# A change to a kernel

A Trainium2 kernel in raw Bass. Each change is traced through the code before it is run; then its result is given, and at the end why.

## The inputs

From the reference program:

~~~python
D_MODEL = 1024
BATCH = 1
SEQ = 1024
DEPTH = 1
DEC_BATCH = 8
DEC_SEQ = 16
PAST_LEN = 256
CHUNK = 64
D_RNN = D_MODEL
RNN_HEADS = 16
RNN_HEAD_DIM = D_RNN // RNN_HEADS
CONV_WIDTH = 4
RG_C = 8.0
D_SGU = D_MODEL
SGU_HEADS = 8
SGU_HEAD_DIM = D_SGU // SGU_HEADS
SGU_CHUNK = 128
D_FF = 2816
D_IN = 2 * D_RNN + 2 * D_SGU + 2 * D_MODEL
N_MOD = 9
EPS = 1e-6
kernel_name = 'hybrid_rglru_sgu_stream_step'
_drawn_inputs = setup_inputs
def setup_inputs(seed: int = 0) -> dict:
    key = jax.random.key(seed)
    ks = iter(jax.random.split(key, 48))
    def nrm(shape, scale):
        return jax.random.normal(next(ks), shape, jnp.float32) * scale
    L, D = DEPTH, D_MODEL
    inp = {}
    inp['x_prompt'] = nrm((BATCH, SEQ, D), 1.0)
    inp['x_sample'] = nrm((DEC_BATCH, DEC_SEQ, D), 1.0)
    inp['cache_conv'] = nrm((L, DEC_BATCH, CONV_WIDTH - 1, D_RNN), 1.0)
    inp['state_rglru'] = nrm((L, DEC_BATCH, D_RNN), 0.5)
    inp['c_prompt'] = nrm((BATCH, D), 1.0)
    inp['c_sample'] = nrm((DEC_BATCH, D), 1.0)
    inp['w_ada_final'] = nrm((D, 2 * D), 0.5 * D ** -0.5)
    inp['b_ada_final'] = nrm((2 * D,), 0.01)
    inp['g_final'] = 1.0 + nrm((D,), 0.02)
    inp['w_ada'] = nrm((L, D, N_MOD * D), 0.5 * D ** -0.5)
    inp['b_ada'] = nrm((L, N_MOD * D), 0.01)
    inp['g_ffn1'] = 1.0 + nrm((L, D), 0.02)
    inp['w_ffn1_gate'] = nrm((L, D, D_FF), D ** -0.5)
    inp['w_ffn1_up'] = nrm((L, D, D_FF), D ** -0.5)
    inp['w_ffn1_down'] = nrm((L, D_FF, D), D_FF ** -0.5)
    inp['g_mix'] = 1.0 + nrm((L, D), 0.02)
    inp['w_in'] = nrm((L, D, D_IN), D ** -0.5)
    inp['w_conv'] = nrm((L, CONV_WIDTH, D_RNN), CONV_WIDTH ** -0.5)
    inp['b_conv'] = nrm((L, D_RNN), 0.01)
    inp['w_rg_a'] = nrm((L, RNN_HEADS, RNN_HEAD_DIM, RNN_HEAD_DIM), RNN_HEAD_DIM ** -0.5)
    inp['b_rg_a'] = nrm((L, D_RNN), 0.01)
    inp['w_rg_x'] = nrm((L, RNN_HEADS, RNN_HEAD_DIM, RNN_HEAD_DIM), RNN_HEAD_DIM ** -0.5)
    inp['b_rg_x'] = nrm((L, D_RNN), 0.01)
    a_c = jax.random.uniform(next(ks), (L, D_RNN), jnp.float32, minval=0.9, maxval=0.999)
    s = a_c ** (1.0 / RG_C)
    inp['rg_lambda'] = jnp.log(s) - jnp.log1p(-s)
    inp['ln_v_g'] = 1.0 + nrm((L, D_SGU), 0.02)
    inp['ln_v_b'] = nrm((L, D_SGU), 0.01)
    inp['w_spatial'] = nrm((L, SGU_HEADS, SGU_CHUNK, SGU_CHUNK), SGU_CHUNK ** -0.5)
    inp['b_spatial'] = 1.0 + nrm((L, SGU_HEADS, SGU_CHUNK), 0.02)
    inp['w_out'] = nrm((L, D, D), D ** -0.5)
    inp['g_ffn2'] = 1.0 + nrm((L, D), 0.02)
    inp['w_ffn2_gate'] = nrm((L, D, D_FF), D ** -0.5)
    inp['w_ffn2_up'] = nrm((L, D, D_FF), D ** -0.5)
    inp['w_ffn2_down'] = nrm((L, D_FF, D), D_FF ** -0.5)
    return inp
def setup_inputs(seed=0):
    import zlib
    import numpy as np
    out = dict(_drawn_inputs(seed))
    spreads = {}
    factors = {'b_ada_final': 4.344,
     'g_final': 27.879,
     'g_ffn1': 8.0,
     'b_rg_a': 31.585,
     'b_rg_x': 8.0,
     'ln_v_g': 23.375,
     'ln_v_b': 45.931,
     'b_spatial': 198.806,
     'g_ffn2': 23.647}
    for name, (base, spread) in spreads.items():
        noise = np.random.default_rng([zlib.crc32(name.encode()), seed]).standard_normal(out[name].shape)
        drawn = base * np.exp(spread * noise) if base else spread * noise
        out[name] = __import__('jax').numpy.asarray(drawn.astype(out[name].dtype))
    for name, factor in factors.items():
        out[name] = (out[name] * factor).astype(out[name].dtype)
    return out
~~~

## The kernel

This version passes the check below. Parts that the changes do not touch are left out, as marked.

~~~python
import numpy as np
import concourse.bass as bass
from concourse import mybir
F32 = mybir.dt.float32
F32R = mybir.dt.float32r
ALU = mybir.AluOpType
ACT = mybir.ActivationFunctionType
ds = bass.ds
P = 128
D = 1024
KT = D // P
SEQ = 1024
NS, LS = 8, 16
NSEQ = 1 + NS
TOK = SEQ + NS * LS
CH = 384
NCH = TOK // CH
PC2 = SEQ - 2 * CH
NT = TOK // P
WS_AFTER = NT + 4
SPATIAL = -(-NT // 2)
S_BANKS = (6, 7, 0, 1, 2)
DFF = 2816
NF = DFF // P
GROUPS = NF // 2
TAPS = 4
HIST = TAPS - 1
EPS = 1e-6
FIRST = 3
FIRST_HALVES = [(1, 0), (1, 1), (0, 0), (0, 1), (2, 0), (2, 1)]
LATER = 11 - FIRST
UNIT = D
RING = 6
NADA = 11 * KT
HALF = D // 2
TAIL = NSEQ + HIST * NSEQ
U_FFN1 = 0
U_V = U_FFN1 + 6 * GROUPS
U_MIX = U_V + 8
U_OUT = U_MIX + 6 * KT
U_FFN2 = U_OUT + 8
U_END = U_FFN2 + 6 * GROUPS
SHIFT1, SCALE1, GATE1, SHIFTM, SCALEM, GATEM, SHIFT2, SCALE2, GATE2, SHIFTF, SCALEF = range(11)
V_G1, V_GM, V_G2, V_GF, V_BCONV, V_WCONV, V_BA, V_BX, V_LAM = 0, 8, 16, 24, 32, 40, 72, 80, 88
NVEC = 96
XW_IN = 2 * NT
XW_FFN1 = XW_IN + 24 * GROUPS
XW_OUT = XW_FFN1 + 24
XW_FFN2 = XW_OUT + 24 * GROUPS
def build(nc, ins, outs):
    cursor = [1152]
    def at(name, shape, dtype=F32, offset=None):
        size = 4 * int(np.prod(shape[1:]))
        if offset is None:
            offset = cursor[0]
            cursor[0] += -(-size // 32) * 32
        return nc.alloc_sbuf_tensor_at(name, shape, dtype, offset=offset, align_bytes=32)
# ... lines 58 to 64 left out
    blk = at("blk", [P, 3])
    epst = at("epst", [P, 8])
    tails = at("tails", [P, KT, TAIL])
    mv = at("mv", [P, NT, 2])
    vstd = at("vstd", [P, NT + 1])
    bnst = at("bnst", [P, NT, 2, 6])
    raw = at("raw", [P, 2, UNIT])
# ... lines 72 to 102 left out
    def over_ring(name, shape):
        offset = first[0]
        first[0] += 4 * int(np.prod(shape[1:]))
        assert first[0] <= xn_at
        return at(name, shape, offset=offset)
# ... lines 108 to 141 left out
    bank = [nc.alloc_psum_tensor(f"bank{i}", [P, 512], F32) for i in range(8)]
    x_dram = nc.dram_tensor("x_dram", [P, KT, TOK], F32).ap()
    vn_dram = nc.dram_tensor("vn_dram", [NT, P, D], F32).ap()
    merged_dram = nc.dram_tensor("merged_dram", [KT, P, TOK], F32).ap()
    rg_dram = nc.dram_tensor("rg_dram", [KT, P, 2 * P], F32).ap()
    def sem(name):
        return nc.alloc_semaphore(name)
# ... lines 149 to 189 left out
    act_evicted = sem("act_evicted")
    vstd_ready = sem("vstd_ready")
    ws_hi_ready = sem("ws_hi_ready")
    xc_hi_ready = sem("xc_hi_ready")
# ... lines 194 to 213 left out
    v_stats = sem("v_stats")
    v_moments = sem("v_moments")
    v_rstd = sem("v_rstd")
    v_centred = sem("v_centred")
# ... lines 218 to 240 left out
    def samples(ap):
        return ap.rearrange("p (b l) -> p b l", b=NS)
    def per_sample(v, k):
        return ada[:, v * KT + k, 1:NSEQ].unsqueeze(2).broadcast_to([P, NS, LS])
    def prompt_scalar(v, k):
        return ada[:, v * KT + k, 0:1]
    def split_hi(act, n, par, slot):
        act.wait_ge(raw_loaded[par], raw_count(n, par))
        nc.scalar.activation(w_hi[:, slot, :], raw[:, par, :], ACT.Copy).then_inc(w_hi_ready, 1)
    def split_lo(dve, n, par, slot):
        dve.wait_ge(w_hi_ready, n + 1)
        nc.vector.tensor_tensor(w_lo[:, slot, :], raw[:, par, :], w_hi[:, slot, :].bitcast(F32),
                                ALU.subtract).then_inc(w_lo_ready, 1)
    def raw_count(n, par):
        if isinstance(n, int):
            return 16 * (n // 2 + 1)
        return n * 8 + (16 - 8 * par)
    def product(pe, out, hi, lo, mov_hi, mov_lo, first, last):
        nc.tensor.matmul(out, hi, mov_hi, start=first, stop=False, skip_group_check=True)
        nc.tensor.matmul(out, hi, mov_lo, start=False, stop=False, skip_group_check=True)
        return nc.tensor.matmul(out, lo, mov_hi, start=False, stop=last, skip_group_check=True)
    def squares_order(i):
        if i == 2:
            return ([(c, k) for k in range(KT - 2) for c in range(NCH)]
                    + [(c, k) for c in range(NCH) for k in (KT - 2, KT - 1)])
        return [(c, k) for c in range(NCH) for k in range(KT)]
    def added(i, pos):
        return i * NCH * (KT - 1) + sum(k > 0 for _, k in squares_order(i)[:pos])
    def residual_written(i, c, k):
        if i == 0:
            return 6 * (c + 1)
        if i == 2:
            if k >= KT - 2:
                return XW_OUT - 6 + 2 * c + k % 2 + 1
            return XW_FFN1 + 6 * (k // 2) + 3 * (k % 2) + c + 1
        return (XW_FFN1 if i == 1 else XW_FFN2) - KT * (NCH - c) + k + 1
    def columns(w, col, width=P):
        return w.rearrange("(k p) n -> p k n", p=P)[:, :, ds(col, width)]
    def add_squares(pool, i):
        for pos, (c, k) in enumerate(squares_order(i)):
            if k == 0:
                continue
            pool.wait_ge(squared, i * NCH * KT + pos + 1)
            if added(i, pos):
                pool.wait_ge(acc_added, added(i, pos))
            nc.gpsimd.tensor_tensor(acc[:, c, :], acc[:, c, :], sq[:, pos % 3, :], ALU.add).then_inc(acc_added, 1)
    def tile_rows(sp, t):
        rows = ins["x_prompt"].rearrange("b (n s) d -> s (b n) d", s=P)
        prompt = min(3 * t + 3, NT - 1)
        sp.dma_start(xrow[:, 3 * t:prompt, :], rows[:, 3 * t:prompt, :]).then_inc(x_loaded[t], 16)
        if prompt < 3 * t + 3:
            sp.dma_start(xrow[:, NT - 1, :], ins["x_sample"].rearrange("b s d -> (b s) d")).then_inc(x_loaded[t], 16)
    def xr_samples(t):
        return t[:, HIST + SEQ:HIST + SEQ + NS * (HIST + LS)].rearrange("p (b l) -> p b l", b=NS)
    block = nc.Block()
    with block:
        @block.sync
        def _(sp):
            def unit(n, par, src, dst=None):
                if not isinstance(n, int) or n >= 2:
                    sp.wait_ge(w_lo_ready, n - 1)
                dst = raw[:, par, :] if dst is None else dst
                sp.dma_start(dst, src).then_inc(raw_loaded[par], 16)
            def wide(par):
                return raw[:, par, :].rearrange("p (k n) -> p k n", k=KT)
# ... lines 306 to 310 left out
            def ada_half(n):
                v, half = FIRST_HALVES[n]
                if n >= 4:
                    sp.wait_ge(ada_mm, n - 3)
                sp.dma_start(w_ada_sb[:, n % 4], columns(w_ada, v * D + half * HALF, HALF))\
                  .then_inc(ada_loaded[n % 4], 16)
            sp.wait_ge(x_loaded[1], 16)
# ... lines 318 to 336 left out
                    def units(*qs):
                        for q in qs:
                            f = (q // 2) % 2 if q < 4 else q - 4
                            if q >= 4:
                                unit(n + q, f, down[ds(col + f * P, P), :])
                            else:
                                unit(n + q, q % 2, columns((gate, up)[q % 2], col + f * P), wide(q % 2))
                    def pieces(*rs):
                        if ada_cols is None:
                            return
                        w, first, c0 = ada_cols
                        for r in rs:
                            sp.wait_ge(piece_lo_ready, g * 8 + r + 1)
                            src = w.rearrange("(k p) n -> p k n", p=P)[:, 2 * (r % 4):2 * (r % 4) + 2,
                                                                      ds((g - first) * D + c0 + (r // 4) * HALF, HALF)]
                            sp.dma_start(ada_raw[:, :].rearrange("p (k n) -> p k n", k=2), src)\
                              .then_inc(piece_loaded, 16)
                    return units, pieces
                def ahead(g, ada_cols=None):
                    units, _ = group(g + 1)
                    _, pieces = group(g, ada_cols)
                    pieces(0, 1)
                    units(0, 1)
                    pieces(2, 3, 4, 5)
                    units(2, 3)
                    pieces(6, 7)
                    units(4, 5)
# ... lines 364 to 377 left out
            for q in range(8):
                half, kp = divmod(q, 4)
                unit(U_V + q, q % 2, w_v[:, 2 * kp:2 * kp + 2, 3 * D + half * HALF:3 * D + (half + 1) * HALF],
                     raw[:, q % 2, :].rearrange("p (k n) -> p k n", k=2))
                if q == 5:
# ... lines 383 to 399 left out
            def mix_units(j):
                n = U_MIX + j * 6
                for q, sec in ((0, 0), (1, 1), (2, 2)):
                    unit(n + q, q % 2, columns(w_in, sec * D + j * P), wide(q % 2))
                if not isinstance(j, int) or j > 0:
                    sp.wait_ge(vn_lo_ready, j)
                sp.dma_start(v_in[:, :].rearrange("p (t c) -> p t c", t=NT),
                             vn_dram.rearrange("t p n -> p t n")[:, :, ds(j * P, P)]).then_inc(v_loaded, 16)
                unit(n + 3, 1, rg_dram.rearrange("k p n -> (k p) n")[ds(j * P, P), :], raw[:, 1, 0:2 * P])
                for q, sec in ((4, 4), (5, 5)):
                    unit(n + q, q % 2, columns(w_in, sec * D + j * P), wide(q % 2))
            def store_merged(j):
                sp.wait_ge(merged_ready, j + 1)
                sp.dma_start(merged_dram.rearrange("k p n -> (k p) n")[ds(j * P, P), :],
                             merged[:, :]).then_inc(spilled, 16)
# ... lines 415 to 419 left out
            def store_vn(b):
                sp.wait_ge(vn_ready, 3 * b + 3)
                sp.dma_start(vn_dram.rearrange("t p n -> p t n")[:, 3 * b:3 * b + 3, :], v_all[:, 3 * b:3 * b + 3, :])\
                  .then_inc(vn_stored[b], 16)
# ... lines 424 to 469 left out
        def _(pool):
            nc.gpsimd.memset(ident[:, :], 0.0).then_inc(const_step, 1)
            nc.gpsimd.memset(ones[:, :], 1.0).then_inc(const_step, 1)
            nc.gpsimd.memset(epst[:, 0:1], EPS).then_inc(const_step, 1)
            pool.wait_ge(const_step, 3)
            nc.gpsimd.affine_select(out=ident[:, :], in_=ident[:, :], compare_op=ALU.not_equal, fill=1.0,
# ... lines 476 to 490 left out
        def _(act):
# ... lines 492 to 509 left out
            def squares(i, lo, hi):
                for pos, (c, k) in list(enumerate(squares_order(i)))[lo:hi]:
                    act.wait_ge(x_written, residual_written(i, c, k))
                    if pos >= 3 and k > 0 and added(i, pos - 2) > 0:
                        act.wait_ge(acc_added, added(i, pos - 2))
                    dst = sq[:, pos % 3, :] if k > 0 else acc[:, c, :]
                    nc.scalar.activation(dst, x[:, k, c * CH:(c + 1) * CH], ACT.Square).then_inc(squared, 1)
            def root(i, c):
                act.wait_ge(sumsq_mm, i * NCH + c + 1)
                nc.scalar.activation(acc[:, c, :], bank[6 + c % 2][:, 0:CH], ACT.Sqrt,
                                     scale=1.0 / D, bias=epst[:, 0:1]).then_inc(std_ready, 1)
            def modulate(i, c, v_shift, v_scale, final=False, blocks=range(KT)):
                if final and c > 0:
                    act.wait_ge(y_turned, 6 * c)
                width = CH if c < NCH - 1 else PC2
                for k in blocks:
# ... lines 526 to 528 left out
                    op = nc.scalar.activation(dst, tbuf[:, k % 2, 0:width], ACT.Identity,
                                              scale=prompt_scalar(v_scale, k), bias=prompt_scalar(v_shift, k))
                    if final:
                        op.then_inc(xf_ready, 1)
# ... lines 533 to 539 left out
            def norm_in_tail(i, v_shift, v_scale, final=False):
                squares(i, 0, KT)
                squares(i, KT, 2 * KT)
                root(i, 0)
                modulate(i, 0, v_shift, v_scale, final)
                root(i, 1)
                squares(i, 2 * KT, 3 * KT)
                modulate(i, 1, v_shift, v_scale, final)
                root(i, 2)
                modulate(i, 2, v_shift, v_scale, final)
            def out_rows(c):
                for s in range(NCH):
                    t = NCH * c + s
                    act.wait_ge(y_turned, 2 * t + 1)
                    if t >= 2:
                        act.wait_ge(y_stored[t % 2], 16 * (t // 2))
                    nc.scalar.activation(yrow[:, t % 2, 0:HALF], bank[(2 * t) % RING][:, :], ACT.Copy)\
                      .then_inc(yrow_act, 1)
            def ffn(base, h0, with_ada):
                def group(g, ada_piece=False, tail=None):
                    def ahead_units(*qs):
                        for q in qs:
                            split_hi(act, g * 6 + (base + RING + q), q % 2, (base + q) % RING)
                    def piece(r):
                        if not ada_piece:
                            return
                        act.wait_ge(ada_mm, g * 8 + (2 * FIRST + r))
                        if r == 4 or r == 8:
                            nc.scalar.activation(ada_row[:, :], bank[6][0:2 * NSEQ, :], ACT.Copy)\
                              .then_inc(ada_row_ready, 1)
                        if r < 8:
                            act.wait_ge(piece_loaded, g * 128 + 16 * (r + 1))
                            nc.scalar.activation(ada_hi[:, :], ada_raw[:, :], ACT.Copy).then_inc(piece_hi_ready, 1)
                    for q in range(6):
                        f, c = divmod(q, NCH)
                        if q == 0:
                            piece(0)
                        act.wait_ge(gate_mm, g * 6 + (h0 + q + 1))
                        if q >= 2:
                            act.wait_ge(h_full, g * 6 + (h0 + q - 1))
                        nc.scalar.activation(silu[:, q % 2, :], bank[c][:, 0:CH], ACT.Silu).then_inc(silu_ready, 1)
                        act.wait_ge(h_full, g * 6 + (h0 + q + 1))
                        nc.scalar.activation(h_hi[:, f, c * CH:(c + 1) * CH], hfull[:, q % 2, :], ACT.Copy)\
                          .then_inc(h_hi_ready, 1)
                        if q == 2 and not (tail and tail[0] == 3):
                            ahead_units(0, 1)
                        if q >= 2:
                            piece(q - 1)
                    piece(5)
                    if not (tail and tail[0] == 3):
                        ahead_units(2, 3)
                    piece(6)
                    piece(7)
                    piece(8)
                    if tail:
                        norm_in_tail(*tail)
                    if not (tail and tail[0] == 3):
                        act.wait_ge(down_mm, g * 24 + (h0 * 4 + 24))
                        ahead_units(4, 5)
                if with_ada:
                    with act.Fori(0, LATER) as g:
                        group(g, ada_piece=True)
                    with act.Fori(LATER, GROUPS - 1) as g:
                        group(g)
                    group(GROUPS - 1, tail=(1, SHIFTM, SCALEM))
                else:
                    with act.Fori(0, GROUPS - 1) as g:
                        group(g)
                    group(GROUPS - 1, tail=(3, SHIFTF, SCALEF, True))
            def first_rows(n):
                act.wait_ge(ada_mm, n + 1)
                if n > 0:
                    act.wait_ge(ada_folded, n)
                nc.scalar.activation(ada_row[0:NSEQ, :], bank[3 + n % 2][0:NSEQ, :], ACT.Copy)\
                  .then_inc(ada_row_ready, 1)
            def first_splits(*ns):
                for n in ns:
                    split_hi(act, n, n % 2, n % RING)
            squares(0, 0, KT)
            act.wait_ge(rg_zeroed, 1)
            for g, name in enumerate(("w_rg_a", "w_rg_x")):
                for h in range(2):
                    src = ins[name].rearrange("o (k h) i j -> h i (o k) j", h=2)[h]
                    act.dma_start(rg_sb[64 * h:64 * h + 64, :, g, 64 * h:64 * h + 64], src).then_inc(rg_loaded, 16)
            act.wait_ge(sp_step, 1)
            nc.scalar.activation(spw[:, 1, :], spw[:, 0, :], ACT.Exp, scale=-1.0).then_inc(sp_exp, 1)
            squares(0, KT, 2 * KT)
            first_rows(0)
            squares(0, 2 * KT, 3 * KT)
            first_rows(1)
            root(0, 0)
            act.wait_ge(x_turned, XW_IN)
            first_splits(0, 1)
            first_rows(2)
            root(0, 1)
            first_splits(2, 3)
            first_rows(3)
            first_rows(4)
            root(0, 2)
            first_rows(5)
            first_splits(4, 5)
            act.wait_ge(mod_step, 1)
            act.wait_ge(ada_ready, 4)
            for c in range(NCH):
                modulate(0, c, SHIFT1, SCALE1)
            ffn(U_FFN1, 0, True)
            act.wait_ge(spilled, 16)
            act.wait_ge(xn_lo_ready, 2 * NCH * KT)
            for half in range(2):
                for t in range(NT):
                    m = half * NT + t
                    act.wait_ge(v_mm, m + 1)
                    nc.scalar.activation(v_all[:, t, half * HALF:(half + 1) * HALF], bank[m % RING][:, :],
                                         ACT.Gelu_apprx_tanh).then_inc(act_evicted, 1)
                    if half == 1 and t % 3 == 2:
                        b = t // 3
                        act.wait_ge(v_moments, t + 1)
                        nc.scalar.activation(vstd[:, 3 * b:3 * b + 3], mv[:, 3 * b:3 * b + 3, 1], ACT.Sqrt,
                                             bias=epst[:, 0:1]).then_inc(vstd_ready, 1)
                    if m == WS_AFTER:
                        for w in range(2):
                            for b in range(2):
                                act.wait_ge(ws_turned, 2 * w + b + 1)
                                nc.scalar.activation(
                                    ws_parts[:, w, 4 * b:4 * b + 4, 0, :],
                                    bank[6 + b][:, :].rearrange("p (h t) -> p h t", h=4), ACT.Copy)\
                                  .then_inc(ws_hi_ready, 1)
                for n in range(U_V + 6 + 4 * half, U_V + 10 + 4 * half):
                    split_hi(act, n, n % 2, n % RING)
            def mix(j):
                def evicts(m, dst, src_bank, func, **kw):
                    return nc.scalar.activation(dst, src_bank, func, **kw).then_inc(act_evicted, 1)
                def section(first, count):
                    act.wait_ge(mix_mm, j * 21 + (first + count))
                def ahead_unit(q):
                    n = j * 6 + (U_MIX + RING + q)
                    split_hi(act, n, q % 2, (U_MIX + q) % RING)
                act.wait_ge(xr_free, j + 2)
                for c in range(NCH):
                    section(c, 1)
                    if c < NCH - 1:
                        evicts(c, xr[:, HIST + c * CH:HIST + (c + 1) * CH], bank[c][:, 0:CH], ACT.Copy)
                    else:
                        nc.scalar.activation(xr[:, HIST + c * CH:HIST + SEQ], bank[c][:, 0:PC2], ACT.Copy)
                        evicts(c, xr_samples(xr)[:, :, HIST:HIST + LS], samples(bank[c][:, PC2:CH]), ACT.Copy)
                ahead_unit(0)
                section(3, 1)
                act.wait_ge(vn_stored[0], 16)
                evicts(3, gg[:, 0:CH], bank[3][:, 0:CH], ACT.Gelu_apprx_tanh)
                act.wait_ge(conv_step, j * 8 + 8)
                nc.scalar.activation(s_hi[:, :], xc[:, :], ACT.Copy).then_inc(xc_hi_ready, 1)
                for c in (1, 2):
                    section(3 + c, 1)
                    evicts(3 + c, gg[:, c * CH:(c + 1) * CH], bank[3 + c][:, 0:CH], ACT.Gelu_apprx_tanh)
                ahead_unit(1)
                for c in range(NCH):
                    section(6 + c, 1)
                    evicts(6 + c, ug[:, c * CH:(c + 1) * CH], bank[c][:, 0:CH], ACT.Gelu_apprx_tanh)
                ahead_unit(2)
                act.wait_ge(vn_stored[1], 16)
                for c in range(NCH):
                    cols = slice(c * CH, (c + 1) * CH)
                    section(9 + 2 * c, 1)
                    evicts(9, ww[:, cols], bank[(9 + 2 * c) % RING][:, 0:CH], ACT.Sigmoid,
                           bias=blk[:, 0:1])
                    section(10 + 2 * c, 1)
                    evicts(10, ii[:, cols], bank[(10 + 2 * c) % RING][:, 0:CH], ACT.Sigmoid,
                           bias=blk[:, 1:2])
                act.wait_ge(v_loaded, j * 16 + 16)
                nc.scalar.activation(s_hi[:, :], v_in[:, :], ACT.Copy).then_inc(vn_hi_ready, 1)
                act.wait_ge(act_evicted, j * 21 + (2 * NT + 15))
                nc.scalar.activation(ww[:, :], ww[:, :], ACT.Tanh, scale=blk[:, 2:3]).then_inc(w_ready, 1)
                act.wait_ge(w_ready, j + 1)
                act.wait_ge(vn_stored[2], 48)
                nc.scalar.activation(rt[:, :], ww[:, :], ACT.Sqrt, scale=4.0).then_inc(root_ready, 1)
                ahead_unit(3)
                for s in range(2):
                    for c in range(NCH):
                        section(15 + 3 * s + c, 1)
                        if s == 1:
                            act.wait_ge(gate_applied, j * 6 + (c + 1))
                        evicts(18 + 3 * s + c, sig[:, c, :], bank[3 + c][:, 0:CH], ACT.Sigmoid)
                    ahead_unit(4 + s)
# ... lines 723 to 728 left out
            for p in range(KT // 2 - 1):
                act.wait_ge(out_mm, p + 1)
                squares(2, 6 * p, 6 * p + 6)
                for n in (U_OUT + 2 * p + 6, U_OUT + 2 * p + 7):
                    split_hi(act, n, n % 2, n % RING)
            squares(2, 18, 20)
            root(2, 0)
# ... lines 736 to 740 left out
            for n in (U_OUT + 12, U_OUT + 13):
                act.wait_ge(out_mm, KT // 2 + 2)
                split_hi(act, n, n % 2, n % RING)
            root(2, 2)
            modulate(2, 1, SHIFT2, SCALE2)
# ... lines 746 to 748 left out
        def _(dve):
# ... lines 750 to 757 left out
            def x_in(t):
                for s in range(3):
                    for b in range(2):
                        dve.wait_ge(x_turned, 6 * t + 2 * s + b + 1)
                        tile = 3 * t + s
                        nc.vector.tensor_copy(
                            x[:, 4 * b:4 * b + 4, tile * P:(tile + 1) * P],
                            bank[2 * s + b][:, :].rearrange("p (k n) -> p k n", k=4)).then_inc(x_written, 1)
# ... lines 766 to 776 left out
            def step(ins_):
                steps[0] += 1
                ins_.then_inc(sp_step, 1)
            def after():
                dve.wait_ge(sp_step, steps[0])
# ... lines 782 to 806 left out
            def scale_gain(v):
                a = ada[:, v * KT:(v + 1) * KT, :]
                g = vecT[:, gains[v]:gains[v] + KT]
                nc.vector.scalar_tensor_tensor(a, a, 1.0, g.unsqueeze(2).broadcast_to([P, KT, NSEQ]),
                                               ALU.add, ALU.mult).then_inc(mod_step, 1)
            def first_half(n):
                v, half = FIRST_HALVES[n]
                dve.wait_ge(ada_folded, n + 1)
                blocks = slice(v * KT + 4 * half, v * KT + 4 * half + 4)
                nc.vector.tensor_tensor(
                    ada[:, blocks, :],
                    bank[n % 3][:, 0:4 * NSEQ].rearrange("p (k n) -> p k n", k=4),
                    badaT[:, blocks].unsqueeze(2).broadcast_to([P, 4, NSEQ]), ALU.add).then_inc(ada_ready, 1)
            def reciprocal(i, c):
                dve.wait_ge(std_ready, i * NCH + c + 1)
                nc.vector.reciprocal(acc[:, c, :], acc[:, c, :]).then_inc(rstd_ready, 1)
            def modulate(i, c, k, v_shift, v_scale, final=False):
                cols = slice(c * CH, (c + 1) * CH)
                n = (i * NCH + c) * KT + k
                if k < KT:
# ... lines 827 to 833 left out
                    nc.vector.tensor_tensor(tbuf[:, k % 2, :], x[:, k, cols], acc[:, c, :], ALU.mult)\
                      .then_inc(t_ready, 1)
                if k > 0 and not final:
                    dve.wait_ge(xn_hi_ready, n)
                    dve.wait_ge(full_ready, n)
# ... lines 839 to 856 left out
            def modulate_chunk(i, c, *vs):
                for k in range(KT + 1):
                    modulate(i, c, k, *vs)
                if len(vs) == 3:
                    out_rows(c)
            def out_rows(c):
                for s in range(NCH):
                    t = NCH * c + s
                    dve.wait_ge(y_turned, 2 * t + 2)
                    if t >= 2:
                        dve.wait_ge(y_stored[t % 2], 16 * (t // 2))
                    nc.vector.tensor_copy(yrow[:, t % 2, HALF:D], bank[(2 * t + 1) % RING][:, :])\
                      .then_inc(yrow_dve, 1)
# ... lines 870 to 882 left out
            def ffn(base, h0, xw0, tmp0, v_gate, with_ada):
                def group(g, ada_piece=False, tail=None):
                    ahead = not (tail and tail[0] == 3)
                    def ahead_units(*qs):
                        if ahead:
                            for q in qs:
                                split_lo(dve, g * 6 + (base + RING + q), q % 2, (base + q) % RING)
                    def piece(r):
                        if ada_piece:
                            dve.wait_ge(piece_hi_ready, g * 8 + r + 1)
                            nc.vector.tensor_tensor(ada_lo[:, :], ada_raw[:, :], ada_hi[:, :].bitcast(F32),
                                                    ALU.subtract).then_inc(piece_lo_ready, 1)
                    def vector_half(half):
                        if ada_piece:
                            dve.wait_ge(ada_folded, g * 2 + (2 * FIRST + half + 1))
                            o = g * KT + (FIRST * KT + 4 * half)
                            nc.vector.tensor_tensor(
                                ada[:, ds(o, 4), :],
                                bank[7][:, half * 4 * NSEQ:(half + 1) * 4 * NSEQ].rearrange("p (k n) -> p k n", k=4),
                                badaT[:, ds(o, 4)].unsqueeze(2).broadcast_to([P, 4, NSEQ]), ALU.add)\
                              .then_inc(ada_ready, 1)
# ... lines 904 to 924 left out
                    for c in range(NCH):
                        for o in range(KT):
# ... lines 927 to 931 left out
                            if m == 9:
                                vector_half(0)
                            if tail and c == NCH - 1 and o >= 2:
                                if o == 2:
                                    reciprocal(tail[0], 0)
# ... lines 937 to 967 left out
            def state_rows():
                for b in range(2):
                    dve.wait_ge(rows_turned, 3 + b)
                    nc.vector.tensor_copy(tailrow[:, b * HALF:(b + 1) * HALF], bank[b][0:TAIL, :])\
                      .then_inc(tail_ready, 1)
# ... lines 973 to 979 left out
            def first_splits(*ns):
                for n in ns:
                    split_lo(dve, n, n % 2, n % RING)
            first_splits(0, 1)
            first_half(2)
            reciprocal(0, 1)
            first_splits(2, 3)
            first_half(3)
            first_half(4)
            reciprocal(0, 2)
            first_half(5)
            first_splits(4, 5)
            dve.wait_ge(mod_step, 1)
            dve.wait_ge(rg_stored, 16)
            for c in range(NCH):
                modulate_chunk(0, c, SHIFT1, SCALE1)
            dve.wait_ge(ada_ready, 2 * FIRST)
            dve.wait_ge(xn_lo_ready, NCH * KT)
            ffn(U_FFN1, 0, XW_IN, 0, GATE1, True)
            def normalise_v(b):
                tiles = range(3 * b, 3 * b + 3)
                dve.wait_ge(v_stats, NT + 3 * b + 3)
                for t in tiles:
                    nc.vector.bn_aggr(mv[:, t, :], bnst[:, t, :, :]).then_inc(v_moments, 1)
                dve.wait_ge(vstd_ready, b + 1)
                nc.vector.reciprocal(vstd[:, 3 * b:3 * b + 3], vstd[:, 3 * b:3 * b + 3]).then_inc(v_rstd, 1)
                dve.wait_ge(v_rstd, b + 1)
                for t in tiles:
                    nc.vector.tensor_scalar(v_all[:, t, :], v_all[:, t, :], mv[:, t, 0:1], vstd[:, t:t + 1],
                                            ALU.subtract, ALU.mult).then_inc(v_centred, 1)
                for t in tiles:
                    dve.wait_ge(v_centred, t + 1)
                    nc.vector.tensor_tensor(v_all[:, t, :], v_all[:, t, :], lng[:, :], ALU.mult).then_inc(v_scaled, 1)
                for t in tiles:
                    dve.wait_ge(v_scaled, t + 1)
                    nc.vector.tensor_tensor(v_all[:, t, :], v_all[:, t, :], lnb[:, :], ALU.add).then_inc(vn_ready, 1)
            for half in range(2):
                if half == 1:
                    dve.wait_ge(ws_loaded, 16 * (4 + NS))
                for t in range(NT):
                    dve.wait_ge(act_evicted, half * NT + t + 1)
                    nc.vector.bn_stats(bnst[:, t, half, :], v_all[:, t, half * HALF:(half + 1) * HALF])\
                      .then_inc(v_stats, 1)
                    if half * NT + t == WS_AFTER:
                        for w in range(2):
                            for b in range(2):
                                dve.wait_ge(ws_hi_ready, 2 * w + b + 1)
                                nc.vector.tensor_tensor(
                                    ws_parts[:, w, 4 * b:4 * b + 4, 1, :],
                                    bank[6 + b][:, :].rearrange("p (h t) -> p h t", h=4),
                                    ws_parts[:, w, 4 * b:4 * b + 4, 0, :].bitcast(F32),
                                    ALU.subtract).then_inc(ws_lo_ready, 1)
                    if half == 1 and t in (2, 5):
                        normalise_v(t // 3)
                if half == 0:
                    for n in range(U_V + 6, U_V + 10):
                        split_lo(dve, n, n % 2, n % RING)
            normalise_v(2)
            for n in range(U_V + 10, U_V + 14):
                split_lo(dve, n, n % 2, n % RING)
            dve.wait_ge(ws_lo_ready, 4)
            nc.vector.memset(vstd[:, NT:NT + 1], 0.0).then_inc(s_evicted, SPATIAL)
            dve.wait_ge(vn_ready, NT)
            nc.vector.memset(xr[:, 0:HIST], 0.0).then_inc(xr_free, 1)
            def mix(j):
                def ahead_unit(q):
                    split_lo(dve, j * 6 + (U_MIX + RING + q), q % 2, (U_MIX + q) % RING)
                xs = xr_samples(xr)
                nc.vector.tensor_copy(blk[:, :], vecT[:, V_BA:V_BA + 3 * KT].rearrange(
                    "p (v k) -> p v k", k=KT)[:, :, ds(j, 1)].rearrange("p v o -> p (v o)"))
                nc.vector.tensor_copy(xs[:, :, 0:HIST],
                                      histT[:, ds(j, 1), 0:NS * HIST].rearrange("p o (b w) -> p (o b) w", b=NS))\
                  .then_inc(xr_free, 1)
                dve.wait_ge(act_evicted, j * 21 + (2 * NT + NCH))
                dve.wait_ge(xr_free, j + 2)
                for w in range(TAPS):
                    tap = vecT[:, ds(j + (V_WCONV + w * KT), 1)]
                    if w > 0:
                        dve.wait_ge(conv_step, j * 8 + 2 * w)
                    pairs = ((xc[:, 0:SEQ], xr[:, w:w + SEQ]), (samples(xc[:, SEQ:TOK]), xs[:, :, w:w + LS]))
                    for dst, src in pairs:
                        if w == 0:
                            nc.vector.tensor_scalar(dst, src, tap, vecT[:, ds(j + V_BCONV, 1)],
                                                    ALU.mult, ALU.add).then_inc(conv_step, 1)
                        else:
                            nc.vector.scalar_tensor_tensor(dst, src, tap, dst, ALU.mult, ALU.add)\
                              .then_inc(conv_step, 1)
                tail = tails[:, ds(j, 1), :].rearrange("p o n -> p (o n)")
                nc.vector.tensor_copy(tail[:, NSEQ:NSEQ + HIST], xr[:, SEQ:SEQ + HIST])
                nc.vector.tensor_copy(tail[:, NSEQ + HIST:TAIL].rearrange("p (b w) -> p b w", b=NS),
                                      xs[:, :, LS:LS + HIST])
                ahead_unit(0)
                dve.wait_ge(xc_hi_ready, j + 1)
                nc.vector.tensor_tensor(s_lo[:, :], xc[:, :], s_hi[:, :].bitcast(F32), ALU.subtract)\
                  .then_inc(xc_lo_ready, 1)
                ahead_unit(1)
                ahead_unit(2)
                dve.wait_ge(vn_hi_ready, j + 1)
                nc.vector.tensor_tensor(s_lo[:, :], v_in[:, :], s_hi[:, :].bitcast(F32), ALU.subtract)\
                  .then_inc(vn_lo_ready, 1)
                dve.wait_ge(w_ready, j + 1)
                nc.vector.tensor_scalar(qn[:, :], ww[:, :], 1.0, -1.0, ALU.add, ALU.mult).then_inc(lru_step, 1)
                L = lambda k: dve.wait_ge(lru_step, j * 9 + k)
                L(1)
                nc.vector.reciprocal(qn[:, :], qn[:, :]).then_inc(lru_step, 1)
                nc.vector.tensor_tensor(ii[:, :], ii[:, :], xc[:, :], ALU.mult).then_inc(lru_step, 1)
                bias = bsb[:, ds(j, 1), :]
                for b in range(SPATIAL):
                    dve.wait_ge(s_mm, j * SPATIAL + (b + 1))
                    tiles = min(2, NT - 2 * b)
                    parts = bank[S_BANKS[b]][:, 0:tiles * 2 * P].rearrange("p (t a l) -> p t a l", t=tiles, a=2)
                    slot = sb[:, b % 2, 0:tiles * P].rearrange("p (t l) -> p t l", t=tiles)
                    if b < SPATIAL - 1:
                        nc.vector.tensor_tensor(slot, parts[:, :, 1, :], bias.broadcast_to([P, tiles, P]),
                                                ALU.add).then_inc(s_step, 1)
                    else:
                        nc.vector.tensor_tensor(samples(sb[:, b % 2, 0:P]), samples(parts[:, 0, 1, :]),
                                                bias[:, :, 0:LS].broadcast_to([P, NS, LS]), ALU.add)\
                          .then_inc(s_step, 1)
                    dve.wait_ge(s_step, j * SPATIAL + (b + 1))
# ... lines 1100 to 1149 left out
            for p in range(KT // 2 - 1):
# ... lines 1151 to 1154 left out
                for n in (U_OUT + 2 * p + 6, U_OUT + 2 * p + 7):
                    split_lo(dve, n, n % 2, n % RING)
            def last_pair(c):
                dve.wait_ge(out_mm, KT // 2 + c)
                for o in range(2):
                    add_gated(bank[3 * o + c], GATEM, KT - 2 + o, c, KT * GROUPS + KT - 2 + o + 1, o)
# ... lines 1161 to 1170 left out
            for n in (U_OUT + 12, U_OUT + 13):
                split_lo(dve, n, n % 2, n % RING)
            reciprocal(2, 2)
            dve.wait_ge(x_written, XW_OUT)
# ... lines 1175 to 1179 left out
        def _(pe):
# ... lines 1181 to 1186 left out
            def x_turn(t):
                pe.wait_ge(x_loaded[t], 16 * (1 + t // 2))
                for s in range(3):
                    for b in range(2):
                        if t > 0:
                            pe.wait_ge(x_written, 6 * (t - 1) + 2 * s + b + 1)
                        for k in range(4):
                            last = nc.tensor.transpose(bank[2 * s + b][:, k * P:(k + 1) * P],
                                                       xrow[:, 3 * t + s, (4 * b + k) * P:(4 * b + k + 1) * P],
                                                       ident[:, :])
                        last.then_inc(x_turned, 1)
# ... lines 1198 to 1207 left out
            def first_half(n):
                pe.wait_ge(ada_loaded[n % 4], 16 * (n // 4 + 1))
                if n >= 2:
                    pe.wait_ge(ada_row_ready, n - 1)
                for k in range(KT):
                    last = nc.tensor.matmul(bank[3 + n % 2][0:NSEQ, :], cT[:, k, 0:NSEQ], w_ada_sb[:, n % 4, k, :],
                                            start=k == 0, stop=k == KT - 1)
                last.then_inc(ada_mm, 1)
            def first_turn(n):
                pe.wait_ge(ada_row_ready, n + 1)
                if n >= 3:
                    pe.wait_ge(ada_ready, n - 2)
                for b in range(4):
                    last = nc.tensor.transpose(bank[n % 3][:, b * NSEQ:(b + 1) * NSEQ], ada_row[0:NSEQ, b * P:(b + 1) * P],
                                               ident[0:NSEQ, 0:NSEQ])
                last.then_inc(ada_folded, 1)
            def sums(i, c):
                pos = max(p for p, (cc, _) in enumerate(squares_order(i)) if cc == c)
                pe.wait_ge(acc_added, added(i, pos + 1))
                if c == 2:
                    pe.wait_ge(std_ready, i * NCH + 1)
                nc.tensor.matmul(bank[6 + c % 2][:, 0:CH], ones[:, :], acc[:, c, :], start=True, stop=True)\
                  .then_inc(sumsq_mm, 1)
# ... lines 1231 to 1247 left out
            def column_job(out, slot, cols, mov_hi, mov_lo):
                for k in range(KT):
                    last = product(pe, out, w_hi[:, slot, k * P:(k + 1) * P], w_lo[:, slot, k * P:(k + 1) * P],
                                   mov_hi[:, k, cols], mov_lo[:, k, cols], k == 0, k == KT - 1)
                return last
            def ffn(i, base, h0, xw0, with_ada):
                def group(g, ada_piece=False, first=False, tail=None):
                    n = g * 6 + base
                    def piece(r):
# ... lines 1257 to 1259 left out
                        for kk in range(2):
                            for part in (ada_hi, ada_lo):
                                k = 2 * (r % 4) + kk
                                last = nc.tensor.matmul(bank[6][0:2 * NSEQ, :], c_parts[:, k, :],
                                                        part[:, kk * HALF:(kk + 1) * HALF],
                                                        start=k == 0 and part is ada_hi,
                                                        stop=k == KT - 1 and part is ada_lo,
                                                        skip_group_check=True)
                        last.then_inc(ada_mm, 1)
                    def fold_half(half):
                        if not ada_piece:
                            return
                        pe.wait_ge(ada_row_ready, g * 2 + (2 * FIRST + half + 1))
                        for b in range(4):
                            o = (4 * half + b) * NSEQ
                            last = nc.tensor.matmul(bank[7][:, o:o + NSEQ], ada_row[:, b * P:(b + 1) * P], fold[:, :],
                                                    start=True, stop=True)
                        last.then_inc(ada_folded, 1)
# ... lines 1278 to 1295 left out
                    for c in range(NCH):
                        pe.wait_ge(h_lo_ready, g * 6 + (h0 + NCH + c + 1))
                        for o in range(KT):
# ... lines 1299 to 1314 left out
                            if m == 7:
                                fold_half(0)
                            if tail is not None and c == NCH - 1 and o == 1:
                                sums(tail, 0)
                    fold_half(1)
# ... lines 1320 to 1332 left out
            ffn(0, U_FFN1, 0, XW_IN, True)
            for half in range(2):
                for t in range(NT):
                    m = half * NT + t
                    pe.wait_ge(xn_lo_ready, (NCH + t // NCH + 1) * KT)
                    if m >= RING:
# ... lines 1339 to 1342 left out
                    for k in range(KT):
                        n = U_V + 4 * half + k // 2
                        if t == 0 and k % 2 == 0:
                            pe.wait_ge(w_lo_ready, n + 1)
                        w = slice((k % 2) * HALF, (k % 2 + 1) * HALF)
# ... lines 1348 to 1363 left out
            def mix(j):
                def free(m):
                    if m < 3:
                        pe.wait_ge(s_evicted, j * SPATIAL + (m + 3))
                    else:
                        pe.wait_ge(act_evicted, j * 21 + (2 * NT - 5 + m))
                def section(m, q):
                    pe.wait_ge(w_lo_ready, j * 6 + (U_MIX + q + 1))
                    for c in range(NCH):
                        free(m + c)
                        column_job(bank[(m + c) % RING][:, 0:CH], (U_MIX + q) % RING,
                                   slice(c * CH, (c + 1) * CH), xn_hi, xn_lo).then_inc(mix_mm, 1)
                section(0, 0)
                section(3, 1)
                section(6, 2)
                pe.wait_ge(w_lo_ready, j * 6 + (U_MIX + 4))
                pe.wait_ge(xc_lo_ready, j + 1)
                slot = (U_MIX + 3) % RING
                for c in range(NCH):
                    cols = slice(c * CH, (c + 1) * CH)
                    for g in range(2):
                        m = 9 + 2 * c + g
                        free(m)
                        w = slice(g * P, (g + 1) * P)
                        product(pe, bank[m % RING][:, 0:CH], w_hi[:, slot, w], w_lo[:, slot, w], s_hi[:, cols],
                                s_lo[:, cols], True, True).then_inc(mix_mm, 1)
                section(15, 4)
                pe.wait_ge(vn_lo_ready, j + 1)
                for b in range(SPATIAL):
                    if b < 2:
                        pe.wait_ge(s_evicted, j * SPATIAL + (b + 1))
                    else:
                        free(16 + b)
                    for t in range(2 * b, min(2 * b + 2, NT)):
                        cols = slice(t * P, (t + 1) * P)
                        w = ws_parts[:, int(t == NT - 1), ds(j, 1), :, :].rearrange("p o a t -> p (o a t)")
                        out = bank[S_BANKS[b]][:, (t % 2) * 2 * P:(t % 2 + 1) * 2 * P]
                        nc.tensor.matmul(out, s_hi[:, cols], w, start=True, stop=False, skip_group_check=True)
                        last = nc.tensor.matmul(out, s_lo[:, cols], w, start=False, stop=True,
                                                skip_group_check=True)
                    last.then_inc(s_mm, 1)
                section(21, 5)
# ... lines 1406 to 1409 left out
            for p in range(KT // 2 - 1):
                pe.wait_ge(w_lo_ready, U_OUT + 2 * p + 2)
                for k in range(KT):
                    pe.wait_ge(m_lo_ready, k + 1)
                    for o in range(2):
                        slot = (U_OUT + 2 * p + o) % RING
                        rows = slice(k * P, (k + 1) * P)
                        for c in range(NCH):
                            if p > 0 and k == 0:
                                pe.wait_ge(x_written, XW_FFN1 + 6 * (p - 1) + 3 * o + c + 1)
                            cols = slice(c * CH, (c + 1) * CH)
# ... lines 1421 to 1424 left out
            for c in range(NCH):
                for o in range(2):
                    pe.wait_ge(x_written, XW_OUT - 12 + 3 * o + c + 1)
                    last = column_job(bank[3 * o + c][:, 0:CH], (U_OUT + KT - 2 + o) % RING,
                                      slice(c * CH, (c + 1) * CH), xn_hi, xn_lo)
                    if c == 1 and o == 0:
                        sums(2, 0)
                last.then_inc(out_mm, 1)
# ... lines 1433 to 1460 left out
_OUTS = (("y_prompt", (1, SEQ, D)), ("y_sample", (NS, LS, D)), ("conv_prompt", (1, 1, HIST, D)),
         ("rglru_prompt", (1, 1, D)), ("sgu_v_prompt", (1, 1, P, D)), ("conv_sample", (1, NS, HIST, D)),
         ("rglru_sample", (1, NS, D)), ("sgu_v_sample", (1, NS, LS, D)))
def kernel(**inputs):
# ... lines 1465 to 1468 left out
    for name, a in inputs.items():
        arrays[f"in_{name}"] = np.ascontiguousarray(a)
        ins[name] = nc.dram_tensor(f"in_{name}", a.shape, F32, kind="ExternalInput").ap()
    for name, shape in _OUTS:
        outs[name] = nc.dram_tensor(f"out_{name}", shape, F32, kind="ExternalOutput").ap()
# ... lines 1474 to 1477 left out
~~~

## The check

Each version is built for the chip and then run in the instruction-level simulator with its race detector on. The run must end, and the outputs must be finite and agree with the reference within bounds. A version can fail by a data race, a semaphore race, a deadlock, NaN or inf, wrong values, a read of memory that it has not written, or a refusal by the build. The simulator fills memory that was never written with NaN and refuses most reads of bytes that still belong to an earlier tile. The race detector takes semaphore waits and drains, with what follows from them, as order. Queue order serves between TensorE's matmuls and transposes, except in the row-tile case below; on another engine it does not order a compute instruction's write after an earlier compute instruction's read, whatever the distance. It also counts as data races, when nothing orders them, two engines on one PSUM bank and 32-partition quadrant, reads included; two matmuls from different row tiles of one tiling mode into one bank and quadrant; and two Pool instructions in which different Q7 cores both read or both write the same 16 partitions, the cores being counted from each operand's start partition. A wait on an engine's compute instruction covers its earlier compute instructions. Most reads of SBUF or PSUM bytes last written under another tensor's name are refused, padding included.

## Change 1, to the kernel above

~~~diff
--- before.py
+++ after.py
@@ -1034,11 +1034,13 @@
                 if half == 0:
                     for n in range(U_V + 6, U_V + 10):
                         split_lo(dve, n, n % 2, n % RING)
-            normalise_v(2)
-            for n in range(U_V + 10, U_V + 14):
-                split_lo(dve, n, n % 2, n % RING)
             dve.wait_ge(ws_lo_ready, 4)
             nc.vector.memset(vstd[:, NT:NT + 1], 0.0).then_inc(s_evicted, SPATIAL)
+            for n in range(U_V + 10, U_V + 12):
+                split_lo(dve, n, n % 2, n % RING)
+            normalise_v(2)
+            for n in range(U_V + 12, U_V + 14):
+                split_lo(dve, n, n % 2, n % RING)
             dve.wait_ge(vn_ready, NT)
             nc.vector.memset(xr[:, 0:HIST], 0.0).then_inc(xr_free, 1)
             def mix(j):
~~~

### Trace

1. One hunk, on the VectorE stream between the `half` loops and `mix`.
   - The pair `dve.wait_ge(ws_lo_ready, 4)` and `nc.vector.memset(vstd[:, NT:NT + 1], 0.0).then_inc(s_evicted, SPATIAL)` moves ahead of `normalise_v(2)`.
   - The splits for n = U_V+10 and U_V+11 move ahead of `normalise_v(2)`.
   - The splits for U_V+12 and U_V+13 stay behind it.
   - Touched, among others: vstd column 9, `raw`, `w_hi`, `w_lo` slots, `mv`, `v_all`; semaphores `ws_lo_ready`, `s_evicted`, `w_hi_ready`, `w_lo_ready`, `v_moments`, `vstd_ready`. No shape or index changes.

2. Constants: NT = 1152/128 = 9, KT = 8, NF = 22, GROUPS = 11, so U_V = 66 and U_MIX = 74. WS_AFTER = 13, SPATIAL = 5. The four splits are n = 76, 77, 78, 79.

3. The moved memset. Can its wait be met? `ws_lo_ready` gets four increments at `half * NT + t == WS_AFTER`, that is half 1, t = 4, earlier on the same engine, so the wait is met. The memset writes vstd column 9. `normalise_v(2)` and the ScalarE root use columns 6:9, which are disjoint bytes.

4. Does releasing `s_evicted` earlier let TensorE overwrite a bank still in use? `free(0)` to `free(2)` in `mix` wait `s_evicted` at 3 to 5 and then write banks 0 to 2. The last v products in those banks are m = 12, 13, 14, read out by ScalarE with `act_evicted`. The last bn_stats trip, half 1 and t = 8, waits `act_evicted` at 18, ahead of the memset on VectorE. Those evictions are therefore done. Banks 6 and 7 were last read by the ws subtractions, which `ws_lo_ready` 4 covers. Nothing opens here.

5. The moved splits. `split_lo(dve, 76, ...)` begins with `dve.wait_ge(w_hi_ready, n + 1)`, so it needs `w_hi_ready` >= 77. Who supplies increment 77? Each `split_hi` on ScalarE adds one:
   - `first_splits` covers n = 0 to 5, giving 6.
   - The first `ffn` has 11 groups of six ahead units, n = 6 to 71, giving 72. The last group's tail is `(1, SHIFTM, SCALEM)`, so its guard `tail[0] == 3` is false and all six run.
   - After half 0, `range(U_V + 6 + 4 * half, U_V + 10 + 4 * half)` is 72 to 75, giving 76.
   - After half 1, the same range is 76 to 79, giving 77 to 80.
   The increment that VectorE needs is thus the first `split_hi` after ScalarE's half 1 tile loop.

6. What does ScalarE wait for before leaving that loop? In half 1, at `t % 3 == 2`:
   - t = 2, b = 0: `act.wait_ge(v_moments, 3)`.
   - t = 5, b = 1: `act.wait_ge(v_moments, 6)`.
   - t = 8, b = 2: `act.wait_ge(v_moments, 9)`.
   The eviction of m = 17 is issued before the last of these, and the splits for 76 to 79 come after the whole loop.

7. Who brings `v_moments` to 9? Only `bn_aggr` in `normalise_v` increments it, three per call. The calls at t = 2 and t = 5 on VectorE give 3 and 6. Increments 7, 8 and 9 come from `normalise_v(2)`. In the old order that call stood before the split for 76, so ScalarE passed its wait, wrote vstd and went on to the splits. Now the call stands after the splits for 76 and 77.

8. Following both streams from VectorE's end of half 1:
   - VectorE passes bn_stats t = 8, passes `ws_lo_ready` 4, does the memset, then stops at `w_hi_ready` >= 77 with the value 76.
   - ScalarE evicts m = 17, then stops at `v_moments` >= 9 with the value 6.
   - ScalarE's 77th increment follows that wait in its own stream, and VectorE's seventh moment follows its wait.
   Could some other engine supply either one? The printed streams of TensorE, Pool and sync increment neither. The Trainium skill gives ScalarE and VectorE strict FIFO queues, so neither passes over its blocked instruction.

9. Does a left-out line matter? Parts of `group`, `piece`, `modulate` and `mix` are left out, but the printed `split_hi` numbering fixes the count at 76, and both blocking waits and their suppliers are printed.

10. Other places. The sync engine's load of units 76 and 77 waits on `w_lo_ready` at 75 and 76, reached by `split_lo(74)` and `split_lo(75)` after half 0, so the loads are not a second block. The splits use the same slots and parities as before, and no operand is new.

11. Weighing: the cycle of steps 5 to 8 is met on every schedule, since it rests only on program order within two engines. No race or bad value shows up before it. The forecast is that the run never ends: VectorE waits for a ScalarE split that itself lies behind a wait for VectorE's last moments.

Verdict before the run: it deadlocks (chance of passing: 2 in 100).

### Result

The version deadlocked.

~~~text
DeadlockException: Deadlock detected!
simulate(): machine quiescent with 22 timeline(s) still parked — deadlock:
  core 0 I-1662: parked on SemWait { wait: SyncWait { sync_type: semaphore, id: 182, ant_name: Some("v_moments"), wait_mode: sem_ge_imm, wait_value: Some(9), wait_reg: None }, receive_overhead_ns: 8 }
  core 0 I-3550: parked on SemWait { wait: SyncWait { sync_type: semaphore, id: 146, ant_name: Some("w_hi_ready"), wait_mode: sem_ge_imm, wait_value: Some(77), wait_reg: None }, receive_overhead_ns: 7 }
[cut]
~~~

## Trying a fix

Steps 5 to 8 found it: I-3550 is VectorE's `w_hi_ready` 77, I-1662 ScalarE's `v_moments` 9. The last `bn_aggr` calls must precede unit 76's split. Unit 77 goes back: the lines that place its load are left out, and in `mix_units` the same load follows `v_in`. The message is cut.

~~~diff
--- before.py
+++ after.py
@@ -1002,4 +1002,6 @@
                 for t in tiles:
                     nc.vector.bn_aggr(mv[:, t, :], bnst[:, t, :, :]).then_inc(v_moments, 1)
+                if b == 2:
+                    split_lo(dve, U_V + 10, (U_V + 10) % 2, (U_V + 10) % RING)
                 dve.wait_ge(vstd_ready, b + 1)
                 nc.vector.reciprocal(vstd[:, 3 * b:3 * b + 3], vstd[:, 3 * b:3 * b + 3]).then_inc(v_rstd, 1)
@@ -1037,8 +1039,6 @@
             dve.wait_ge(ws_lo_ready, 4)
             nc.vector.memset(vstd[:, NT:NT + 1], 0.0).then_inc(s_evicted, SPATIAL)
-            for n in range(U_V + 10, U_V + 12):
-                split_lo(dve, n, n % 2, n % RING)
             normalise_v(2)
-            for n in range(U_V + 12, U_V + 14):
+            for n in range(U_V + 11, U_V + 14):
                 split_lo(dve, n, n % 2, n % RING)
             dve.wait_ge(vn_ready, NT)
~~~

VectorE now brings `v_moments` to 9 before it waits for `w_hi_ready` 77, so ScalarE can take its root and split unit 76. The four splits keep their order and counts, and the memset stays early. Slot 4 is free, since `act_evicted` 18 follows the last v product. The remaining risk is the left-out load order: if sync loads unit 76 only after the last `store_vn`, a second deadlock shows. Chance of passing: 64 in 100.

The patched version passed the check.

The run confirms that the patch, with the three `bn_aggr` calls ahead of unit 76's split and unit 77's split back behind `normalise_v(2)`, cures the deadlock; it does not test the first move without the second. It was not run on a chip. "must precede" holds only while ScalarE's root stays ahead of its `split_hi`; moving that root is another place to mend. Unit 77's return rests on a guess at left-out load lines, and gives up its early split. The memset and unit 76 stay ahead of the normalising.

## Why change 1 failed

The deciding rule is that two in-order streams must not each wait for an increment that the other issues behind its own wait. The cycle comes from the code; the Trainium skill's PSUM page gives both queues as strict FIFO. Before the change `normalise_v(2)` came first on VectorE, so the same ScalarE lines were safe. A chip would hang too.

The trace in hindsight. The forecast was right, and by the real cause: steps 5 to 8 decided it, and they hold. The count of 66 ahead units in step 5 uses the printed numbering of `ahead_units`; step 9 names the left-out lines, and the message agrees with the count. Step 10 concludes too much with "so the loads are not a second block": the `w_lo_ready` waits of the two loads are met, but the lines that place those loads among the `vn_dram` stores and the `v_in` load are left out. If unit 77's load follows the first `v_in` load, as inside `mix_units`, it waits for the last stores and so for `vn_ready` 9, and its early split would be a second block. The forecast did not rest on this. Step 4's question about the earlier `s_evicted` release rests on the code: the patched version keeps that earlier memset and passed, so the simulator raised no objection.

To carry over. When a block that waits on another engine is moved past a block that feeds that engine, write out both engines' orders and count each semaphore at the first moved wait; here, while ScalarE's root stays ahead of its `split_hi`, the increments that ScalarE waits for had to stay ahead of the moved wait.
